# Modulated two-layer forward pass with attention, recurrent mixers and gated feed-forward

A Trainium2 kernel in raw Bass, and a series of changes to it. Each change is traced through the code, then its result is given.

The kernel runs eight GEMMs in sequence, with attention and convolution steps interleaved into `ab` and recurrent steps into `cd`. Weight chunks stream through a ring of four slots: the sync engine loads them, the scalar engine makes the high part, the vector engine and pool make the low part, and the tensor engine multiplies both. Half 0 of a body accumulates in banks 0 to 3 and half 1 in banks 4 to 7, so that one set can be read while the other is filled. Modulation vectors are built beside this: the vector engine adds weighted chunks, pool folds two partial accumulators, and the tensor engine reduces the result. Counting semaphores such as `chunk_used`, `tile_out`, `mod_added`, `mod_folded` and `mod_reduced` order all of it.

## The inputs

The reference program's inputs, by name, type and shape:

~~~text
x: float32 [1, 256, 2048]
c: float32 [1, 2048]
mod_w: float32 [2, 2048, 12288]
mod_b: float32 [2, 12288]
norm_mix_g: float32 [2, 2048]
norm_ffn_g: float32 [2, 2048]
ffn_w1: float32 [2, 2048, 5632]
ffn_w3: float32 [2, 2048, 5632]
ffn_w2: float32 [2, 5632, 2048]
ab_w_in: float32 [1, 2048, 6144]
ab_conv_w: float32 [1, 3, 1024]
ab_w_out: float32 [1, 2048, 2048]
cd_w_in: float32 [1, 2048, 6152]
cd_gate_b: float32 [1, 8]
rg_conv_w: float32 [1, 4, 1024]
rg_conv_b: float32 [1, 1024]
rg_wa: float32 [1, 8, 128, 128]
rg_ba: float32 [1, 1024]
rg_wx: float32 [1, 8, 128, 128]
rg_bx: float32 [1, 1024]
rg_lambda: float32 [1, 1024]
cd_w_out: float32 [1, 2048, 2048]
final_norm_g: float32 [2048]
~~~

## The kernel

This version passes the check below. Parts that the changes do not touch are left out, as marked.

~~~python
from contextlib import ExitStack
import concourse.bass as bass
from concourse import mybir
F32 = mybir.dt.float32
F32R = mybir.dt.float32r
ALU = mybir.AluOpType
ACT = mybir.ActivationFunctionType
AX = mybir.AxisListType
P = 128
T = 256
D = 2048
KD = D // P
FFN = 5632
KF = FFN // P
HEADS_A = 8
HEADS_D = 4
TILES_D = 2
CHUNK_K = 2
GROUP = 4
RING = 4
MOD_GROUPS = 48
MOD_CHUNKS = KD // CHUNK_K
EPS = 1e-6
VECTORS = {}
# ... lines 25 to 29 left out
N_VECTORS = _at
TABLES = {}
# ... lines 32 to 34 left out
    _at += _n
N_TABLES = _at
class Gemm:
    def __init__(self, kind, ktiles, mods, loop=None, after=None, drained=False, fed=None):
        self.kind, self.bodies, self.mods, self.loop = kind, len(mods), mods, loop
        self.n = ktiles // CHUNK_K
        self.before = after if not drained else None
        self.fed = fed
        self.begins = after is None
        self.drained = drained
        self.quad0 = after.quad0 + after.bodies * after.n // 2 if after else 0
        self.tile0 = after.tile0 + after.bodies * 2 * GROUP if after else 0
        self.group0 = after.group0 + sum(after.mods) if after else 8
    def parts(self):
        lo, hi = self.loop or (self.bodies, self.bodies)
        return [*range(lo), *([(lo, hi)] if self.loop else []), *range(hi, self.bodies)]
    def m(self, i):
        return self.mods[i] if isinstance(i, int) else self.mods[self.loop[0]]
    def offset(self, half):
        return (half * self.n) % RING
    def quads(self, i, half):
        return self.quad0 + i * (self.n // 2) + (half * self.n - self.offset(half)) // RING
    def tiles(self, i, half):
        return self.tile0 + i * (2 * GROUP) + half * GROUP
    def groups(self, i, half):
        m = self.m(i)
        inside = half * (m // 2)
        if isinstance(i, int):
            return self.group0 + sum(self.mods[:i]) + inside
        lo = self.loop[0]
        return self.group0 + sum(self.mods[:lo]) + (i - lo) * m + inside
    def mod_chunk(self, i, half, j):
        m = self.m(i)
        if m == 1 and self.begins and isinstance(i, int) and i == 0:
            return (0, j) if half else None
        if m == 1 and j % 2 == 1:
            return 0, half * 4 + j // 2
        if m == 2 and j < MOD_CHUNKS:
            return 0, j
        if m == 4 and j < 8:
            return 0, j
        if m == 4 and 12 <= j < 20:
            return 1, j - 12
        return None
    def mod_add(self, i, half, j):
        if self.drained and isinstance(i, int) and i == 0:
            return (0, j) if half else None
        return self.mod_chunk(i, half, j)
    def reduced_after(self, i, half, j):
        m = self.m(i)
        if (m == 1 and half == 1 and j == 6) or (m == 2 and j == min(8, self.n - 2)) or (m == 4 and j == 8):
            return 0
        if m == 4 and j == 20:
            return 1
        return None
    def carries(self, i, half):
        return self.m(i) in (2, 4) or (self.m(i) == 1 and half == 1)
# ... lines 92 to 112 left out
def wait(eng, sem, value):
    if not isinstance(value, int) or value > 0:
        eng.wait_ge(sem, value)
def trunk(nc, x_t, weights, mod_weights, vectors, tables, distances, futures, gate_b, rg_w, out_t):
    ab, ab_out, up0, down0, cd, cd_out, up1, down1 = plan()
    gemms = (ab, ab_out, up0, down0, cd, cd_out, up1, down1)
    with ExitStack() as ctx:
        def sb(name, shape, dt=F32):
            return ctx.enter_context(nc.sbuf_tensor(name, shape, dt))
        def sem(name):
            return ctx.enter_context(nc.semaphore(name))
# ... lines 124 to 141 left out
        with nc.sbuf_tensor("mixer", [P, 2 * KF, T], F32) as mixer:
            pass
        hidden = sb("hidden", [P, KF, 2, T], F32R)
        bank = [ctx.enter_context(nc.psum_tensor(f"bank{b}", [P, 512], F32)) for b in range(8)]
# ... lines 146 to 230 left out
        def v(name):
            a, b = VECTORS[name]
            return vec[:, a:b]
        def t(name):
            a, b = TABLES[name]
            return tab[:, a:b]
# ... lines 237 to 255 left out
        def tiles(a, b):
            return mixer[:, a:b, :]
        def flat(a, b):
            return mixer[:, a:b, :].rearrange("p a t -> p (a t)")
        V_A = 16
# ... lines 261 to 268 left out
        Q_D, K_D, V_D, G_RG, OG = 8, 16, 24, 32, 40
# ... lines 270 to 284 left out
        def chunk_low(gm, i, half, j):
            jj = j + gm.offset(half)
            q = gm.quads(i, half) + jj // RING
            return low_ready_pool if jj % 2 else low_ready, q * (RING // 2) + jj % RING // 2 + 1
        RESIDUALS = {ab_out: 0, down0: 1, cd_out: 2, down1: 3}
# ... lines 290 to 299 left out
        def accumulator(acc, k):
            return acc[:, k] if acc is mod_acc else acc[:, k * 2:k * 2 + 2].rearrange("p a t -> p (a t)")
        def square_bank(n):
            return bank[5] if n == 0 else bank[0]
        def idle(half, n):
            return bank[4 * (1 - half) + n]
# ... lines 306 to 310 left out
        def _(sp):
# ... lines 312 to 330 left out
            def first_half():
                for q in range(4):
                    if q:
                        for j in range(MOD_CHUNKS):
                            load_mod(2 * q, j)
                    for j in (2 * q, 2 * q + 1):
                        load_raw(ab, 0, 0, j)
                    for j in range(MOD_CHUNKS):
                        load_mod(2 * q + 1, j)
            def body(gm, i):
                for half in range(2):
                    if gm is ab and isinstance(i, int) and (i, half) == (0, 0):
                        first_half()
                        continue
                    for j in range(gm.n):
                        m = gm.mod_chunk(i, half, j)
                        if m:
                            load_mod(gm.groups(i, half) + m[0], m[1])
                        load_raw(gm, i, half, j)
                        if gm is cd and (i, half, j) == (0, 0, 3):
                            sp.wait_ge(tile_out, gm.tile0)
                            sp.wait_ge(square_sum, 3)
                            sp.dma_start(flat(56, 64), rg_w).then_inc(rg_landed, 16)
                            sp.dma_start(gate_flat[:, 0:904], futures).then_inc(futures_landed, 16)
# ... lines 355 to 362 left out
            for a, b in parts:
                sp.wait_ge(normalised, b)
                sp.dma_start(out_view[:, a:b], tiles(a, b)).then_inc(out_landed, 16)
            sp.wait_ge(out_landed, 16 * len(parts))
        @block.gpsimd
        def _(pool):
            def split(gm, i, half, j, ready=low_ready_pool):
                jj = j + gm.offset(half)
                s = jj % RING
                pool.wait_ge(high_ready, gm.quads(i, half) * RING + jj + 1)
                nc.gpsimd.tensor_tensor(low[:, s], raw[:, s], high[:, s].bitcast(F32),
                                        ALU.subtract).then_inc(ready, 1)
            def fold(group, acc=mod_acc):
                pool.wait_ge(mod_added, (group + 1) * MOD_CHUNKS)
                a = accumulator(acc, 0)
                nc.gpsimd.tensor_tensor(a, a, accumulator(acc, 1), ALU.add).then_inc(mod_folded, 1)
            def first_half():
                for q in range(4):
                    fold(2 * q, cross)
                    split(ab, 0, 0, 2 * q, low_ready)
                    split(ab, 0, 0, 2 * q + 1)
                    fold(2 * q + 1, summed)
                    if q == 0:
                        pool.wait_ge(inverse_ready, 1)
                        for k in range(KD):
                            nc.gpsimd.tensor_tensor(mixer[:, k], x[:, k], inv_rms[:, 0],
                                                    ALU.mult).then_inc(normed_ready, 1)
            def body(gm, i):
                for half in range(2):
                    if gm is ab and isinstance(i, int) and (i, half) == (0, 0):
                        first_half()
                        continue
                    for j in range(gm.n):
                        jj = j + gm.offset(half)
                        if jj % 2:
                            split(gm, i, half, j)
                        m = gm.mod_add(i, half, j)
                        if m and m[1] == MOD_CHUNKS - 1:
                            fold(gm.groups(i, half) + m[0])
            for gm in gemms:
                for part in gm.parts():
                    if isinstance(part, int):
                        body(gm, part)
                    else:
                        with pool.Fori(*part) as i:
                            body(gm, i)
        @block.scalar
        def _(act):
            steps = [0]
            def link(ins):
                steps[0] += 1
                ins.then_inc(act_step, 1)
                act.wait_ge(act_step, steps[0])
# ... lines 416 to 421 left out
            def copy_cross(gm, i, half, f):
                wait(act, tile_out, gm.tiles(i, half) + f - GROUP + 1)
                nc.scalar.copy(cross[:, f], bank[4 * half + f][:, T:2 * T]).then_inc(cross_copied, 1)
            def after_tile(gm, i, half, f):
                if gm.kind == "swiglu" and half == 0:
                    act.wait_ge(tile_out, gm.tiles(i, 0) + f + 1)
                    nc.scalar.activation(gate[:, f], gate[:, f], ACT.Silu).then_inc(gate_ready, 1)
                elif gm.kind == "swiglu":
# ... lines 430 to 441 left out
            def first_half():
                for q in range(4):
                    for j in (2 * q, 2 * q + 1):
                        split_high(ab, 0, 0, j)
                    for j in (2 * q, 2 * q + 1):
                        feed(ab, j)
            def body(gm, i):
                for half in range(2):
                    before, _ = gm.previous(i, half)
                    first = isinstance(i, int) and (i, half) == (0, 0)
                    if first and gm is ab:
                        first_half()
                        continue
                    for j in range(gm.n):
                        if first and gm.fed is not None and j >= RING:
                            feed(gm, j)
                        if not (first and j < RING and prefilled(gm)):
                            split_high(gm, i, half, j)
                        if fed_by(gm, i, half) and j >= RING:
                            feed(fed_by(gm, i, half), j - RING)
                        if before and 2 <= j < 2 + GROUP:
                            if j == 2:
                                act.wait_ge(chunk_used, gm.quads(i, half) * RING + gm.offset(half))
                            copy_cross(*before, j - 2)
                        if before and 3 <= j < 3 + GROUP:
                            after_tile(*before, j - 3)
                        if gm in (ab, cd) and isinstance(i, int):
                            mixer_step(gm, 2 * i + half, half, j)
                        if gm is cd_out and first and j == 5:
                            act.wait_ge(tile_out, cd_out.tile0)
                            nc.scalar.activation(tiles(OG + 4, OG + 8), tiles(OG + 4, OG + 8),
                                                 ACT.Sigmoid).then_inc(og_ready, 1)
# ... lines 474 to 531 left out
            def mixer_step(gm, n, half, j):
                if gm is ab:
                    attention_step(n, half, j)
                else:
                    layer1_step(n, half, j)
            def attention_step(n, half, j):
# ... lines 538 to 543 left out
                if 7 <= n <= 10 and j == 7:
                    for h in (2 * (n - 7), 2 * (n - 7) + 1):
                        act.wait_ge(probs_turned, h + 1)
                        wait(act, heads_out, h - 1)
                        nc.scalar.copy(probs_t(h), idle(half, h % 2)[:, 0:384]).then_inc(probs_stored, 1)
                if 6 <= n <= 9 and j == 6:
                    act.wait_ge(tables_landed, 48)
# ... lines 551 to 553 left out
                if 6 <= n <= 9 and j == 7:
                    for h in (2 * (n - 6), 2 * (n - 6) + 1):
                        act.wait_ge(scores_max, h + 1)
                        for q, (a, b) in enumerate(((0, 128), (128, 384))):
                            c = 2 * h + q
                            nc.scalar.activation(probs(h)[:, a:b], probs(h)[:, a:b], ACT.Exp, bias=small[:, c:c + 1],
                                                 accum_out=small[:, 16 + c:17 + c]).then_inc(probs_exp, 1)
                if 8 <= n <= 11 and j == 1:
                    for h in (2 * (n - 8), 2 * (n - 8) + 1):
                        act.wait_ge(heads_out, h + 1)
                        nc.scalar.copy(mixer[:, h], idle(1 - half, h % 2)[:, 0:T]).then_inc(heads_stored, 1)
            def rg_gates(gs, half):
                for g, b in gs:
                    act.wait_ge(rg_products, g + 1)
                    for q, (name, at) in enumerate((("rg_ba", 72), ("rg_bx", 80))):
                        nc.scalar.activation(mixer[:, at + g], idle(half, b)[:, q * T:q * T + T], ACT.Sigmoid,
                                             bias=v(name)[:, g:g + 1]).then_inc(rg_sigmoid, 1)
            def layer1_step(n, half, j):
                if (n, j) == (0, 6):
                    nc.scalar.activation(gates_w[:, :, 0], w_gates, ACT.Copy).then_inc(gates_high, 1)
                if (n, j) == (1, 7):
                    act.wait_ge(gates_done, 1)
                    nc.scalar.copy(gate_cross, idle(half, 0)[0:16, T:2 * T]).then_inc(gates_copied, 1)
                if (n, j) == (2, 1):
                    link(nc.scalar.activation(small[:, 40:48], v("rg_lambda"), ACT.Abs))
                    nc.scalar.activation(small[:, 40:48], small[:, 40:48], ACT.Exp, scale=-1.0).then_inc(lam_exp, 1)
                if (n, j) == (2, 3):
                    act.wait_ge(lam_exp1, 1)
                    nc.scalar.activation(small[:, 48:56], small[:, 40:48], ACT.Ln).then_inc(lam_log, 1)
                if (n, j) == (3, 0):
                    act.wait_ge(f_rows, 1)
                    link(nc.scalar.activation(row(2), row(1), ACT.Abs))
                    nc.scalar.activation(row(2), row(2), ACT.Exp, scale=-1.0).then_inc(f_exp, 1)
                if (n, j) == (3, 2):
                    act.wait_ge(f_exp1, 1)
                    nc.scalar.activation(row(2), row(2), ACT.Ln).then_inc(f_log, 1)
                if (n, j) == (3, 6):
                    act.wait_ge(m_rows, 1)
                    nc.scalar.activation(row(3), row(2), ACT.Exp, scale=-1.0).then_inc(m_exp, 1)
                if (n, j) == (4, 7):
                    rg_gates(((0, 0), (1, 1), (2, 2)), half)
                if (n, j) == (5, 7):
                    rg_gates(((3, 0), (4, 1), (5, 2)), half)
                if (n, j) == (6, 0):
                    rg_gates(((6, 0), (7, 1)), 1 - half)
                if n in (6, 7) and j == 7:
                    for h in (2 * (n - 6), 2 * (n - 6) + 1):
                        act.wait_ge(w_minus, h + 1)
                        nc.scalar.activation(decay(h), decay(h), ACT.Exp, scale=-1.0).then_inc(w_exp, 1)
                if (n, j) == (7, 1):
                    act.wait_ge(log_a_ready, 1)
                    link(nc.scalar.activation(tiles(0, 8), tiles(72, 80), ACT.Exp))
                    nc.scalar.activation(tiles(72, 80), tiles(72, 80), ACT.Tanh, scale=-1.0).then_inc(a_ready, 1)
# ... lines 607 to 619 left out
                if (n, j) == (10, 6):
                    act.wait_ge(tile_out, cd.tiles(5, 0))
                    nc.scalar.activation(tiles(G_RG, G_RG + 8), tiles(G_RG, G_RG + 8),
                                         ACT.Gelu_apprx_tanh).then_inc(gelu_ready, 1)
                if (n, j) == (11, 6):
                    act.wait_ge(tile_out, cd.tiles(5, 1))
                    nc.scalar.activation(tiles(OG, OG + 4), tiles(OG, OG + 4), ACT.Sigmoid).then_inc(og_ready, 1)
            act.wait_ge(vectors_landed, 16)
# ... lines 628 to 648 left out
        def _(dve):
            steps = [0]
            def link(ins):
                steps[0] += 1
                ins.then_inc(dve_step, 1)
                dve.wait_ge(dve_step, steps[0])
# ... lines 655 to 658 left out
                    return
                dve.wait_ge(high_ready, gm.quads(i, half) * RING + jj + 1)
                nc.vector.tensor_tensor(low[:, s], raw[:, s], high[:, s].bitcast(F32),
                                        ALU.subtract).then_inc(low_ready, 1)
            def add_mod(group, j, acc=mod_acc):
                s = j % RING
                dve.wait_ge(mod_landed[s], group * 32 + 16 * (j // RING + 1))
                for k in range(CHUNK_K):
                    w, cs = mod_raw[:, s, k], cond[:, 2 * j + k:2 * j + k + 1]
                    a = accumulator(acc, k)
                    if j == 0:
                        ins = nc.vector.tensor_scalar(a, w, cs, None, ALU.mult)
                    else:
                        if k == 0:
                            dve.wait_ge(mod_added, group * MOD_CHUNKS + j)
                        ins = nc.vector.scalar_tensor_tensor(a, w, cs, a, ALU.mult, ALU.add)
                ins.then_inc(mod_added, 1)
            def store_mod(group, b):
                dve.wait_ge(mod_reduced, group + 1)
                nc.vector.tensor_tensor(mod[:, bass.ds(group * 4, 4)], b[:, 0:4],
                                        v("mod_b")[:, bass.ds(group * 4, 4)], ALU.add).then_inc(mod_ready, 1)
            def first_half():
                for q in range(5):
                    for j in range(2 * MOD_CHUNKS):
                        if q < 4:
                            group = 2 * q + j // MOD_CHUNKS
                            if j % MOD_CHUNKS == 0:
                                wait(dve, mod_reduced, group - 1)
                            add_mod(group, j % MOD_CHUNKS, (cross, summed)[group % 2])
                        if (q, j) == (0, 12):
                            inverse(0, inverse_ready)
                        if q == 0:
                            continue
                        if j == 2:
                            for group in (2 * q - 2, 2 * q - 1):
                                store_mod(group, bank[6 + group % 2])
                            dve.wait_ge(mod_ready, 2 * q)
                            scale, at = mod[:, 8 * q - 8:8 * q - 4], slice(4 * q - 4, 4 * q)
                            nc.vector.scalar_tensor_tensor(norm_gain[:, at], scale, 1.0, gain[:, 0, at],
                                                           ALU.add, ALU.mult).then_inc(gain_ready, 1)
                            dve.wait_ge(gain_ready, q)
                            dve.wait_ge(normed_ready, 4 * q)
                            for k in range(4 * q - 4, 4 * q):
                                ins = nc.vector.tensor_scalar(mixer[:, 48 + k], mixer[:, k], norm_gain[:, k:k + 1],
                                                              shift_column(ab, k), ALU.mult, ALU.add)
                            link(ins)
                        if j in (3, 4):
                            for k in range(4 * q - 4 + 2 * (j - 3), 4 * q - 2 + 2 * (j - 3)):
                                dve.wait_ge(feed_high, k + 1)
                                nc.vector.tensor_tensor(acts[:, k, 1], mixer[:, 48 + k], acts[:, k, 0].bitcast(F32),
                                                        ALU.subtract).then_inc(feed_low, 1)
                dve.wait_ge(low_ready, MOD_CHUNKS // 2)
            def tile_done(gm, i, half, f):
                tile = gm.tiles(i, half) + f
                dve.wait_ge(cross_copied, tile + 1)
                main = bank[4 * half + f][:, 0:T]
                if gm.kind == "store":
                    nc.vector.tensor_tensor(mixer[:, bass.ds(i * 8 + 4 * half + f, 1)],
                                            cross[:, f:f + 1], main.rearrange("p (a t) -> p a t", a=1),
                                            ALU.add).then_inc(tile_out, 1)
                elif gm.kind == "residual":
                    layer = 0 if gm in (ab_out, down0) else 1
                    gates = mod_part(layer, 2 if gm in (ab_out, cd_out) else 5)
                    nc.vector.tensor_tensor(summed[:, f], cross[:, f], main, ALU.add).then_inc(tile_out, 1)
                    dve.wait_ge(tile_out, tile + 1)
                    n = i * 8 + 4 * half + f
                    nc.vector.scalar_tensor_tensor(x[:, n], summed[:, f], gates[:, n:n + 1], x[:, n],
                                                   ALU.mult, ALU.add).then_inc(x_updated, 1)
                elif half == 0:
                    nc.vector.tensor_tensor(gate[:, f], cross[:, f], main, ALU.add).then_inc(tile_out, 1)
                else:
                    h0 = 0 if gm is up0 else KF
                    wait(dve, hidden_high, h0 + (i - 1) * GROUP + f + 1)
                    nc.vector.tensor_tensor(summed[:, f], cross[:, f], main, ALU.add).then_inc(tile_out, 1)
                    dve.wait_ge(tile_out, tile + 1)
                    dve.wait_ge(gate_ready, h0 + i * GROUP + f + 1)
                    nc.vector.tensor_tensor(summed[:, f], summed[:, f], gate[:, f],
                                            ALU.mult).then_inc(hidden_ready, 1)
# ... lines 737 to 754 left out
                    ins.then_inc(squares_added, 1)
            def body(gm, i):
                for half in range(2):
                    groups = gm.groups(i, half)
                    before, carried = gm.previous(i, half)
                    first = isinstance(i, int) and (i, half) == (0, 0)
                    if first and gm is ab:
                        first_half()
                        continue
                    fetch = 0 if gm is ab and isinstance(i, int) and i >= 3 else 2
                    for j in range(gm.n):
                        if first and gm.fed is not None and j >= RING:
                            feed(gm, j)
                        if not (first and j < RING and prefilled(gm)):
                            split_low(gm, i, half, j)
                        if fed_by(gm, i, half) and j >= RING:
                            feed(fed_by(gm, i, half), j - RING)
                        if j == fetch and carried:
                            store_mod(groups - 1, idle(1 - half, 3))
                        if j == 12 and gm.m(i) == 4:
                            store_mod(groups, idle(half, 3))
                        if before and 2 <= j < 2 + GROUP:
                            tile_done(*before, j - 2)
                        if before and 4 <= j < 4 + GROUP:
                            after_tile(*before, j - 4)
                        m = gm.mod_add(i, half, j)
                        if m:
                            if m[1] == 0:
                                dve.wait_ge(mod_reduced, groups + m[0])
                            add_mod(groups + m[0], m[1])
                        if gm in (ab, cd) and isinstance(i, int):
                            mixer_step(gm, 2 * i + half, half, j)
                        if first and gm is ab_out and j in (0, 1):
                            conv_tile(6 + j)
                        if first and gm is ab_out and j == 5:
                            dve.wait_ge(tile_out, ab_out.tile0)
                            link(nc.vector.tensor_tensor(tiles(76, 80), tiles(76, 80), tiles(44, 48), ALU.mult))
                            nc.vector.tensor_copy(small[:, 94:95], small[:, 95:96]).then_inc(conv_ready, 1)
                        if first and gm is cd_out and j == 5:
                            gate_heads(1)
            def gemm(gm):
                if prefilled(gm):
                    inverse(norms[gm][0])
# ... lines 798 to 810 left out
            def drain(gm, following=None):
# ... lines 812 to 821 left out
                if following:
                    n, layer, part = norms[following]
                    dve.wait_ge(mod_ready, (layer * 6 + part + 2) * 4)
                    link(nc.vector.scalar_tensor_tensor(norm_gain[:], mod_part(layer, part + 1), 1.0,
                                                        gain[:, n], ALU.add, ALU.mult))
            def inverse(n, ready=None):
                dve.wait_ge(rms_ready, n + 1)
                ins = nc.vector.reciprocal(inv_rms[:, 0], rms)
                if ready:
                    ins.then_inc(ready, 1)
                else:
                    link(ins)
# ... lines 834 to 841 left out
            def feed(gm, j):
                if gm in norms:
                    for k in (2 * j, 2 * j + 1):
                        if k + 2 < KD:
                            normed(k + 2)
                        low_part(gm, k)
                else:
                    dve.wait_ge(feed_high, KD * gm.fed + 2 * j + 2)
                    nc.vector.tensor_tensor(acts[:, 2 * j:2 * j + 2, 1], y_pair(gm, j),
                                            acts[:, 2 * j:2 * j + 2, 0].bitcast(F32),
                                            ALU.subtract).then_inc(feed_low, 2)
            def mixer_step(gm, n, half, j):
                if gm is ab:
                    attention_step(n, half, j)
                    conv_step(n, j)
                else:
                    layer1_step(n, half, j)
            def attention_step(n, half, j):
                if 6 <= n <= 9 and j == 7:
                    pair = (2 * (n - 6), 2 * (n - 6) + 1)
                    for h in pair:
# ... lines 863 to 869 left out
                        nc.vector.reduce_max(small[:, 2 * h + 1:2 * h + 2], p[:, 128:384], AX.X,
                                             negate=True).then_inc(scores_max, 1)
                    for h in pair:
                        p = probs(h)
# ... lines 874 to 877 left out
                        nc.vector.tensor_scalar(p[:, 128:384], p[:, 128:384], small[:, 33 + 2 * h:34 + 2 * h],
                                                None, ALU.mult).then_inc(probs_ready, 1)
            def conv_tile(g):
                u, y = mixer[:, 64 + g], mixer[:, 72 + g]
                link(nc.vector.tensor_scalar(y, u, taps[:, g, 2:3], None, ALU.mult))
                link(nc.vector.scalar_tensor_tensor(y[:, 1:T], u[:, 0:T - 1], taps[:, g, 1:2], y[:, 1:T],
                                                    ALU.mult, ALU.add))
                link(nc.vector.scalar_tensor_tensor(y[:, 2:T], u[:, 0:T - 2], taps[:, g, 0:1], y[:, 2:T],
                                                    ALU.mult, ALU.add))
            def conv_step(n, j):
                if (n, j) == (8, 6):
                    dve.wait_ge(tile_out, ab.tiles(4, 0))
                    link(nc.vector.tensor_tensor(tiles(64, 68), tiles(24, 28), tiles(28, 32), ALU.mult))
                if n == 10 and j < 4:
                    conv_tile(j)
                if (n, j) == (10, 6):
                    dve.wait_ge(tile_out, ab.tiles(4, 1))
                    nc.vector.tensor_tensor(tiles(72, 76), tiles(72, 76), tiles(32, 36), ALU.mult).then_inc(conv_ready, 1)
                if (n, j) == (11, 6):
                    dve.wait_ge(tile_out, ab.tiles(5, 1))
                    link(nc.vector.tensor_tensor(tiles(68, 72), tiles(36, 40), tiles(40, 44), ALU.mult))
                if (n, j) == (11, 7):
                    conv_tile(4)
                    conv_tile(5)
            def rg_conv_tile(g):
                u, y = mixer[:, g], mixer[:, 64 + g]
                link(nc.vector.tensor_scalar(y, u, rtaps[:, g, 3:4], v("rg_conv_b")[:, g:g + 1], ALU.mult, ALU.add))
                for k in range(2, -1, -1):
                    s = 3 - k
                    ins = nc.vector.scalar_tensor_tensor(y[:, s:T], u[:, 0:T - s], rtaps[:, g, k:k + 1], y[:, s:T],
                                                         ALU.mult, ALU.add)
                    if k:
                        link(ins)
                    else:
                        ins.then_inc(rg_conv_ready, 1)
            def gate_heads(q):
                dve.wait_ge(og_ready, q + 1)
                dve.wait_ge(head_done, 2 * q + 2)
                y = tiles(Q_D + 4 * q, Q_D + 4 * q + 4)
                nc.vector.tensor_tensor(y, y, tiles(OG + 4 * q, OG + 4 * q + 4), ALU.mult).then_inc(mlstm_y_ready, 1)
            def layer1_step(n, half, j):
                if (n, j) == (0, 7):
                    dve.wait_ge(gates_high, 1)
                    nc.vector.tensor_tensor(gates_w[:, :, 1], w_gates, gates_w[:, :, 0].bitcast(F32),
                                            ALU.subtract).then_inc(gates_split, 1)
                if (n, j) == (1, 7):
                    dve.wait_ge(gates_copied, 1)
                    nc.vector.tensor_tensor(gate_sums, gate_cross, idle(half, 0)[0:16, 0:T],
                                            ALU.add).then_inc(gates_summed, 1)
                if (n, j) == (2, 2):
                    dve.wait_ge(lam_exp, 1)
                    nc.vector.tensor_scalar(small[:, 40:48], small[:, 40:48], 1.0, None, ALU.add).then_inc(lam_exp1, 1)
                if (n, j) == (2, 4):
                    link(nc.vector.tensor_scalar(small[:, 32:40], v("rg_lambda"), -1.0, 0.0, ALU.mult, ALU.max))
                    dve.wait_ge(lam_log, 1)
                    link(nc.vector.tensor_tensor(small[:, 32:40], small[:, 32:40], small[:, 48:56], ALU.add))
                    link(nc.vector.tensor_scalar(small[:, 32:40], small[:, 32:40], -8.0, None, ALU.mult))
                if (n, j) == (2, 7):
                    dve.wait_ge(gates_rows, 1)
                    link(nc.vector.tensor_scalar(row(0), idle(half, 0)[0:4, 0:T], gbias[0:4, 0:1], None, ALU.add))
                    nc.vector.tensor_scalar(row(1), idle(half, 0)[0:4, T:2 * T], gbias[0:4, 1:2], None,
                                            ALU.add).then_inc(f_rows, 1)
                if (n, j) == (3, 1):
                    dve.wait_ge(f_exp, 1)
                    nc.vector.tensor_scalar(row(2), row(2), 1.0, None, ALU.add).then_inc(f_exp1, 1)
                if (n, j) == (3, 3):
                    dve.wait_ge(f_log, 1)
# ... lines 945 to 947 left out
                    link(nc.vector.tensor_tensor_scan(row(1), row(0), row(0), 0.0, ALU.max, ALU.max))
                    nc.vector.tensor_tensor(row(2), row(3), row(1), ALU.add).then_inc(m_rows, 1)
                if n == 2 and j >= 6:
                    dve.wait_ge(tile_out, cd.tiles(1, 0))
                    rg_conv_tile(j - 6)
                if n == 3 and j % 2 == 0:
# ... lines 954 to 956 left out
                if (n, j) == (5, 1):
                    dve.wait_ge(a_turned, 1)
                    nc.vector.tensor_copy(small[:, 80:88], idle(1 - half, 3)[:, 0:8]).then_inc(a_stored, 1)
                if (n, j) == (6, 4):
                    dve.wait_ge(rg_sigmoid, 16)
# ... lines 962 to 1023 left out
            gemm(down1)
            drain(down1)
            inverse(final_norm)
            for k in range(KD):
                nc.vector.scalar_tensor_tensor(mixer[:, k], x[:, k], gain[:, final_norm, k:k + 1], inv_rms[:, 0],
                                               ALU.mult, ALU.mult).then_inc(normalised, 1)
        @block.tensor
        def _(pe):
            def sum_mod(group, b, acc=mod_acc):
                pe.wait_ge(mod_folded, group + 1)
                a = accumulator(acc, 0)
                for f in range(4):
                    ins = pe.matmul(b[:, f:f + 1], a[:, f * P:f * P + P], ones[:, 0:1], start=True, stop=True)
                ins.then_inc(mod_reduced, 1)
            def multiply(gm, half, j, k, f):
                operand = hidden if gm in (down0, down1) else acts
                kt, s, b = CHUNK_K * j + k, (j + gm.offset(half)) % RING, bank[4 * half + f]
                wl, wh = low[:, s, k, f * P:f * P + P], high[:, s, k, f * P:f * P + P]
                last = kt == CHUNK_K * gm.n - 1
                if last:
                    pe.matmul(b[:, T:2 * T], wl, operand[:, kt, 0], start=False, stop=False)
                ins = pe.matmul(b[:], wh, operand[:, kt].rearrange("p a t -> p (a t)"),
                                start=(kt == 0), stop=last)
                if not last:
                    ins = pe.matmul(b[:, T:2 * T], wl, operand[:, kt, 0], start=False, stop=False)
                return ins
# ... lines 1050 to 1052 left out
                    pe.wait_ge(*chunk_low(gm, i, half, j))
                for f in range(GROUP):
                    for j in js:
                        for k in range(CHUNK_K):
                            ins = multiply(gm, half, j, k, f)
                        if f == GROUP - 1:
                            ins.then_inc(chunk_used, 1)
                    if f < GROUP - 1:
                        ins.then_inc(tile_multiplied, 1)
            def keep_warm(b, times):
                for _ in range(times):
                    pe.matmul(b[:, 0:T], ident, t("ones"), start=True, stop=True)
            def first_half():
                for q in range(4):
                    for group in (2 * q, 2 * q + 1):
                        wait(pe, mod_ready, group - 1)
                        if group == 7:
                            pe.wait_ge(mod_added, 8 * MOD_CHUNKS - 2)
                            keep_warm(bank[4], 4)
                        sum_mod(group, bank[6 + group % 2], (cross, summed)[group % 2])
                        if group == 7:
                            keep_warm(bank[4], 3)
                    for j in (2 * q, 2 * q + 1):
                        pe.wait_ge(*chunk_low(ab, 0, 0, j))
                        for k in range(CHUNK_K):
                            pe.wait_ge(feed_low, CHUNK_K * j + k + 1)
                            for f in range(GROUP):
                                ins = multiply(ab, 0, j, k, f)
                        ins.then_inc(chunk_used, 1)
            def body(gm, i):
                for half in range(2):
                    groups = gm.groups(i, half)
                    first = isinstance(i, int) and (i, half) == (0, 0)
                    if first and gm is ab:
                        first_half()
                        pe.wait_ge(rms_ready, 1)
                        pe.wait_ge(mod_ready, 8)
                        continue
                    if gm in (ab, cd) and isinstance(i, int):
                        banks_back(gm, 2 * i + half)
                    if first and gm is cd_out:
                        pe.wait_ge(head_done, HEADS_D)
                    for j in range(gm.n):
                        if is_drained(gm, i, half) and j >= gm.n - 2:
                            if j == gm.n - 2:
                                last_chunks(gm, i, half)
                        else:
                            pe.wait_ge(*chunk_low(gm, i, half, j))
                            if first and gm.fed is None:
                                pe.wait_ge(hidden_low, (0 if gm is down0 else KF) + 2 * j + 2)
                            for k in range(CHUNK_K):
                                if first and gm.fed is not None:
                                    pe.wait_ge(feed_low, KD * gm.fed + CHUNK_K * j + k + 1)
                                for f in range(GROUP):
                                    if j == 0 and k == 0:
                                        wait(pe, tile_out, gm.tiles(i, half) + f - 2 * GROUP + 1)
                                        if f == GROUP - 1:
                                            pe.wait_ge(mod_ready, groups)
                                    ins = multiply(gm, half, j, k, f)
                            ins.then_inc(chunk_used, 1)
                        if gm in (ab, cd) and isinstance(i, int):
                            if j == 3:
                                wait(pe, tile_out, gm.tiles(i, half))
                            mixer_step(gm, 2 * i + half, half, j)
                        r = gm.reduced_after(i, half, j)
                        if r is not None:
                            pe.wait_ge(tile_out, gm.tiles(i, half))
                            sum_mod(groups + r, idle(half, 3))
            def gemm(gm):
                for part in gm.parts():
                    if isinstance(part, int):
                        body(gm, part)
                    else:
                        with pe.Fori(*part) as i:
                            body(gm, i)
            def norm(n):
                pe.wait_ge(tile_out, (ab_out, down0, cd_out, down1)[n - 1].tiles(1, 1))
                keep_warm(bank[1], 3)
                pe.wait_ge(squares_added, n * (KD - 1))
                pe.matmul(square_bank(n)[:, 0:T], mean, square_acc, start=True, stop=False)
                pe.wait_ge(x_squared, 4 + n * KD)
                pe.matmul(square_bank(n)[:, 0:T], mean, square[:, (KD - 1) % 2], start=False,
                          stop=True).then_inc(square_sum, 1)
                if n != final_norm:
                    keep_warm(bank[1], 6)
            def turn_values(first_tile, b, dst):
                for q in range(4):
                    src = mixer[:, first_tile + 4 * (b % 2) + q, P * (b // 2):P * (b // 2) + P]
                    ins = pe.transpose(dst[:, q * P:q * P + P], src, ident)
                ins.then_inc(v_turned, 1)
            def banks_back(gm, n):
                if gm is ab:
                    if n == 7:
                        pe.wait_ge(v_stored, 4)
# ... lines 1147 to 1155 left out
            def mixer_step(gm, n, half, j):
                if gm is ab:
                    attention_step(n, half, j)
                else:
                    layer1_step(n, half, j)
# ... lines 1161 to 1286 left out
AB_ORDER = [0, 1, 2, 3, 4, 5, 8, 10, 6, 9, 11, 7]
CD_ORDER = [0, 1, 4, 5, 6, 7, 8, 9, 2, 3, 10, 11]
FIRST_MODS = [4, 0, 5, 1, 6, 2, 7, 3]
def kernel(**inputs):
# ... lines 1291 to 1294 left out
    def columns(vector):
        return vector.reshape(-1, 128).T
# ... lines 1297 to 1342 left out
    args = [nc.dram_tensor(k, w.shape, F32, kind="ExternalInput").ap() for k, w in arrays.items()]
    out = nc.dram_tensor("out_t", (D, T), F32, kind="ExternalOutput").ap()
# ... lines 1345 to 1348 left out
~~~

## The check

Each version is built for the chip and then run in the instruction-level simulator with its race detector on. The run must end, and the outputs must be finite and agree with the reference within bounds. A version can fail by a data race (a PSUM bank conflict among them), a semaphore race, a deadlock, NaN or inf, wrong values, a read of memory that it has not written, or a refusal by the build. The simulator fills memory that was never written with NaN and refuses most reads of bytes that still belong to an earlier tile.

## Change 1, to the kernel above

~~~diff
--- before.py
+++ after.py
@@ -573,7 +573,7 @@
                     nc.scalar.activation(gates_w[:, :, 0], w_gates, ACT.Copy).then_inc(gates_high, 1)
                 if (n, j) == (1, 7):
                     act.wait_ge(gates_done, 1)
-                    nc.scalar.copy(gate_cross, idle(half, 0)[0:16, T:2 * T]).then_inc(gates_copied, 1)
+                    nc.scalar.copy(small[:, 0:32], idle(half, 0)[:, 0:32]).then_inc(gates_copied, 1)
                 if (n, j) == (2, 1):
                     link(nc.scalar.activation(small[:, 40:48], v("rg_lambda"), ACT.Abs))
                     nc.scalar.activation(small[:, 40:48], small[:, 40:48], ACT.Exp, scale=-1.0).then_inc(lam_exp, 1)
@@ -594,7 +594,7 @@
                     rg_gates(((0, 0), (1, 1), (2, 2)), half)
                 if (n, j) == (5, 7):
                     rg_gates(((3, 0), (4, 1), (5, 2)), half)
-                if (n, j) == (6, 0):
+                if (n, j) == (6, 2):
                     rg_gates(((6, 0), (7, 1)), 1 - half)
                 if n in (6, 7) and j == 7:
                     for h in (2 * (n - 6), 2 * (n - 6) + 1):
@@ -665,7 +665,7 @@
                 dve.wait_ge(mod_landed[s], group * 32 + 16 * (j // RING + 1))
                 for k in range(CHUNK_K):
                     w, cs = mod_raw[:, s, k], cond[:, 2 * j + k:2 * j + k + 1]
-                    a = accumulator(acc, k)
+                    a = acc[:, k] if acc is mod_acc else acc[:, k * 2:k * 2 + 2].rearrange("p a t -> p (a t)")
                     if j == 0:
                         ins = nc.vector.tensor_scalar(a, w, cs, None, ALU.mult)
                     else:
@@ -679,6 +679,8 @@
                                         v("mod_b")[:, bass.ds(group * 4, 4)], ALU.add).then_inc(mod_ready, 1)
             def first_half():
                 for q in range(5):
+                    if q == 1:
+                        inverse(0)
                     for j in range(2 * MOD_CHUNKS):
                         if q < 4:
                             group = 2 * q + j // MOD_CHUNKS
~~~

This change makes the scalar engine copy 32 columns into `small` in place of `gate_cross`, moves the last `rg_gates` call to step (6, 2), inlines `accumulator` in `add_mod`, and adds `inverse(0)` at `q == 1`. Two things are to be checked: whether `gate_cross` is written before the vector engine adds it into `gate_sums`, and whether the added write of `inv_rms` is ordered after the `pool` engine's reads.

The removed line was the scalar engine's copy of `idle(half, 0)[0:16, T:2 * T]` into `gate_cross`. Its replacement writes `small[:, 0:32]` and still raises `gates_copied`, so at (1, 7) the vector engine passes its wait and adds a `gate_cross` that this copy no longer fills. That fault lies in `cd`, four GEMMs behind `ab`.

In `first_half` the vector engine runs `inverse(0, inverse_ready)` at (0, 12). Pool runs `fold(1, summed)`, which needs `mod_added` at 16, and after `pool.wait_ge(inverse_ready, 1)` issues 16 products that read `inv_rms[:, 0]`. The sixteenth `add_mod` is the vector engine's last work of `q == 0`.

Right behind it stands the new `inverse(0)`. Its wait, `rms_ready` at 1, was already met. It writes `inv_rms[:, 0]` and raises `dve_step`, which no pool line awaits, and `normed_ready` is not consulted until `j == 2`. Write and reads are unordered, a data race met long before `cd`. Both reciprocals take the same `rms`, so the rewrite stores the same values again.

Verdict: it fails with a data race.

Result: the version failed with a data race.

~~~text
RaceCondition: Single-core race (core 0)
READ(mixer) without proper synchronization with prior op WRITE(mixer) which is DVE instruction #35, but this READ is only synchronized with DVE instructions through #34.
Prior Instruction I-6229 : DVE Reciprocal wait:S[rms_ready]>=1 out=[dt.float32@mixer_set+8448:[[22528, 128], [1, 256]]] in=[dt.float32@mixer_set+8192:[[22528, 128], [1, 256]]]  update:S[dve_step]++1
Current Instruction I-2284 :  PL TensorTensor wait:S[inverse_ready]>=1 out=[dt.float32@mixer_set:[[22528, 128], [1, 256]]] in=[dt.float32@x_set:[[4096, 128], [1, 256]], dt.float32@mixer_set+8448:[[22528, 128], [1, 256]]] op=AluOpType.mult  update:S[normed_ready]++1
~~~

## Change 2, to the kernel above

~~~diff
--- before.py
+++ after.py
@@ -888,7 +888,7 @@
                 if (n, j) == (8, 6):
                     dve.wait_ge(tile_out, ab.tiles(4, 0))
                     link(nc.vector.tensor_tensor(tiles(64, 68), tiles(24, 28), tiles(28, 32), ALU.mult))
-                if n == 10 and j < 4:
+                if n == 9 and j < 4:
                     conv_tile(j)
                 if (n, j) == (10, 6):
                     dve.wait_ge(tile_out, ab.tiles(4, 1))
@@ -896,9 +896,9 @@
                 if (n, j) == (11, 6):
                     dve.wait_ge(tile_out, ab.tiles(5, 1))
                     link(nc.vector.tensor_tensor(tiles(68, 72), tiles(36, 40), tiles(40, 44), ALU.mult))
-                if (n, j) == (11, 7):
-                    conv_tile(4)
-                    conv_tile(5)
+                if n == 11 and j >= 6:
+                    conv_tile(4 + 2 * (j - 6))
+                    conv_tile(5 + 2 * (j - 6))
             def rg_conv_tile(g):
                 u, y = mixer[:, g], mixer[:, 64 + g]
                 link(nc.vector.tensor_scalar(y, u, rtaps[:, g, 3:4], v("rg_conv_b")[:, g:g + 1], ALU.mult, ALU.add))
@@ -920,10 +920,11 @@
                     dve.wait_ge(gates_high, 1)
                     nc.vector.tensor_tensor(gates_w[:, :, 1], w_gates, gates_w[:, :, 0].bitcast(F32),
                                             ALU.subtract).then_inc(gates_split, 1)
-                if (n, j) == (1, 7):
+                if (n, j) == (2, 0):
                     dve.wait_ge(gates_copied, 1)
-                    nc.vector.tensor_tensor(gate_sums, gate_cross, idle(half, 0)[0:16, 0:T],
-                                            ALU.add).then_inc(gates_summed, 1)
+                    g4 = small[:, 0:32].rearrange("p (s b n) -> p s b n", s=2, b=2)
+                    nc.vector.tensor_tensor(small[:, 64:80].rearrange("p (s n) -> p s n", s=2), g4[:, :, 0],
+                                            g4[:, :, 1], ALU.add).then_inc(gates_summed, 1)
                 if (n, j) == (2, 2):
                     dve.wait_ge(lam_exp, 1)
                     nc.vector.tensor_scalar(small[:, 40:48], small[:, 40:48], 1.0, None, ALU.add).then_inc(lam_exp1, 1)
@@ -1030,10 +1031,16 @@
         @block.tensor
         def _(pe):
             def sum_mod(group, b, acc=mod_acc):
-                pe.wait_ge(mod_folded, group + 1)
-                a = accumulator(acc, 0)
+                if acc is mod_acc:
+                    pe.wait_ge(mod_folded, group - 7)
+                    parts = [acc[:, 0]]
+                else:
+                    pe.wait_ge(mod_added, (group + 1) * MOD_CHUNKS)
+                    parts = [acc[:, k * 2:k * 2 + 2].rearrange("p a t -> p (a t)") for k in range(CHUNK_K)]
                 for f in range(4):
-                    ins = pe.matmul(b[:, f:f + 1], a[:, f * P:f * P + P], ones[:, 0:1], start=True, stop=True)
+                    for n, a in enumerate(parts):
+                        ins = pe.matmul(b[:, f:f + 1], a[:, f * P:f * P + P], ones[:, 0:1],
+                                        start=(n == 0), stop=(n == len(parts) - 1))
                 ins.then_inc(mod_reduced, 1)
             def multiply(gm, half, j, k, f):
                 operand = hidden if gm in (down0, down1) else acts
~~~

This change moves several `conv_tile` calls, takes the gate sum from `small[:, 0:32]` into `small[:, 64:80]`, and gives `sum_mod` a two-part sum and new waits. Two things are to be checked: whether the gate sum's source and destination are those the scalar copy fills and later readers use, and whether `sum_mod`'s waits and operands agree with the `fold` calls that pool still issues.

At step (1, 7) the scalar engine still writes `gate_cross` and raises `gates_copied`. The vector engine waits for that count at (2, 0) but reads `small[:, 0:32]`, and it stores into `small[:, 64:80]` in place of `gate_sums`. The count guards a buffer that the sum does not read. This fault sits in `cd`.

In the `first_half` of `ab`, pool still issues `fold(2 * q, cross)`. For group 0 it waits for `mod_added` at 8, then overwrites `accumulator(cross, 0)`, which is `cross[:, 0:2]`, with the sum of both parts. `sum_mod` for group 0 now waits for the same `mod_added` at 8, and its matmul with `n == 0` reads `cross[:, 0:2]`. The wait on `mod_folded` remains only in the `mod_acc` branch.

One increment releases both engines, and nothing orders the fold's write against the matmul's read. Read early, the parts count once; read after the fold, `cross[:, 2:4]` is counted twice. This data race arises at group 0, before `cd` begins.

Verdict: it fails with a data race.

Result: the version failed with a data race.

~~~text
RaceCondition: Single-core race (core 0)
READ(cross) without proper synchronization with prior op WRITE(cross) which is Pool instruction #6, but this READ is only synchronized with Pool instructions through #4.
Prior Instruction I-2276 :  PL TensorTensor wait:S[mod_added]>=8 out=[dt.float32@cross_set:[[1024, 128], [1, 512]]] in=[dt.float32@cross_set:[[1024, 128], [1, 512]], dt.float32@cross_set+512:[[1024, 128], [1, 512]]] op=AluOpType.add  update:S[mod_folded]++1
Current Instruction I-10062 :  PE Matmult wait:S[mod_added]>=8 out=[dt.float32@bank6_set:[[512, 128], [1, 1]]] in=[dt.float32@tab_set+128:[[512, 128], [1, 1]], dt.float32@cross_set:[[1024, 128], [1, 128]]] start_tensor_calc=True stop_tensor_calc=False tile_size=(128, 128) tile_position=(0, 0) 
~~~

## Change 3, to the kernel above

~~~diff
--- before.py
+++ after.py
@@ -41,7 +41,6 @@
         self.before = after if not drained else None
         self.fed = fed
         self.begins = after is None
-        self.drained = drained
         self.quad0 = after.quad0 + after.bodies * after.n // 2 if after else 0
         self.tile0 = after.tile0 + after.bodies * 2 * GROUP if after else 0
         self.group0 = after.group0 + sum(after.mods) if after else 8
@@ -76,10 +75,6 @@
         if m == 4 and 12 <= j < 20:
             return 1, j - 12
         return None
-    def mod_add(self, i, half, j):
-        if self.drained and isinstance(i, int) and i == 0:
-            return (0, j) if half else None
-        return self.mod_chunk(i, half, j)
     def reduced_after(self, i, half, j):
         m = self.m(i)
         if (m == 1 and half == 1 and j == 6) or (m == 2 and j == min(8, self.n - 2)) or (m == 4 and j == 8):
@@ -396,7 +391,7 @@
                         jj = j + gm.offset(half)
                         if jj % 2:
                             split(gm, i, half, j)
-                        m = gm.mod_add(i, half, j)
+                        m = gm.mod_chunk(i, half, j)
                         if m and m[1] == MOD_CHUNKS - 1:
                             fold(gm.groups(i, half) + m[0])
             for gm in gemms:
@@ -761,7 +756,7 @@
                     if first and gm is ab:
                         first_half()
                         continue
-                    fetch = 0 if gm is ab and isinstance(i, int) and i >= 3 else 2
+                    fetch = 0 if (gm is ab and isinstance(i, int) and i >= 3) or (gm is ab_out and first) else 2
                     for j in range(gm.n):
                         if first and gm.fed is not None and j >= RING:
                             feed(gm, j)
@@ -777,15 +772,15 @@
                             tile_done(*before, j - 2)
                         if before and 4 <= j < 4 + GROUP:
                             after_tile(*before, j - 4)
-                        m = gm.mod_add(i, half, j)
+                        m = gm.mod_chunk(i, half, j)
                         if m:
                             if m[1] == 0:
                                 dve.wait_ge(mod_reduced, groups + m[0])
                             add_mod(groups + m[0], m[1])
                         if gm in (ab, cd) and isinstance(i, int):
                             mixer_step(gm, 2 * i + half, half, j)
-                        if first and gm is ab_out and j in (0, 1):
-                            conv_tile(6 + j)
+                        if first and gm is ab_out and j in (3, 4):
+                            conv_tile(3 + j)
                         if first and gm is ab_out and j == 5:
                             dve.wait_ge(tile_out, ab_out.tile0)
                             link(nc.vector.tensor_tensor(tiles(76, 80), tiles(76, 80), tiles(44, 48), ALU.mult))
@@ -888,9 +883,10 @@
                 if (n, j) == (8, 6):
                     dve.wait_ge(tile_out, ab.tiles(4, 0))
                     link(nc.vector.tensor_tensor(tiles(64, 68), tiles(24, 28), tiles(28, 32), ALU.mult))
-                if n == 10 and j < 4:
-                    conv_tile(j)
-                if (n, j) == (10, 6):
+                if n == 10 and j in (5, 6):
+                    conv_tile(2 * (j - 5))
+                    conv_tile(2 * (j - 5) + 1)
+                if (n, j) == (10, 7):
                     dve.wait_ge(tile_out, ab.tiles(4, 1))
                     nc.vector.tensor_tensor(tiles(72, 76), tiles(72, 76), tiles(32, 36), ALU.mult).then_inc(conv_ready, 1)
                 if (n, j) == (11, 6):
~~~

This change replaces `mod_add` with `mod_chunk`, fetches the carried modulation at step 0 of `ab_out`, and moves six `conv_tile` calls and one product later. Two things are to be checked: whether `load_mod`, `add_mod` and `fold` take the same chunks in an order whose waits can all be met, and whether each `conv_tile` finishes before the product on its tiles and the `conv_ready` increment for them.

The sync engine calls `load_mod` with `gm.mod_chunk(i, half, j)`, and `add_mod` and `fold` now take the same function. With `m == 1`, body 0 of `ab` aside, it yields `half * 4 + j // 2` at odd `j`: chunks 0 to 3 at steps 1, 3, 5, 7 of half 0, and 4 to 7 at those steps of half 1. `fold` is issued at chunk 7, where the eighth `add_mod` brings `mod_added` to `(group + 1) * MOD_CHUNKS`, the value it awaits. At step 0 of `ab_out`, `store_mod(groups - 1, ...)` waits for `mod_reduced` at `groups`, and chunk 0 waits for the same number. That sum belongs to the preceding body and stands ahead of the `ab_out` matmuls, so no circle closes. In body 0 of a drained GEMM chunk 0 now waits in half 0 in place of half 1, but again for the sum of an earlier body, which the tensor engine issues ahead of that GEMM's matmuls.

Every operation in `conv_tile` goes through `link`. Tiles 0 to 3 run at steps 5 and 6 of `n == 10`, from inputs linked at (8, 6), and the product on `tiles(72, 76)` follows at step 7. Tiles 4 and 5 stay at (11, 7). Tiles 6 and 7 run at steps 3 and 4 of `ab_out`, ahead of the product at step 5. Each `conv_ready` increment follows its four tiles.

Verdict: it passes the check.

Result: the version passed the check.

## Change 4, on top of change 3

~~~diff
--- before.py
+++ after.py
@@ -1062,12 +1062,7 @@
                 for q in range(4):
                     for group in (2 * q, 2 * q + 1):
                         wait(pe, mod_ready, group - 1)
-                        if group == 7:
-                            pe.wait_ge(mod_added, 8 * MOD_CHUNKS - 2)
-                            keep_warm(bank[4], 4)
                         sum_mod(group, bank[6 + group % 2], (cross, summed)[group % 2])
-                        if group == 7:
-                            keep_warm(bank[4], 3)
                     for j in (2 * q, 2 * q + 1):
                         pe.wait_ge(*chunk_low(ab, 0, 0, j))
                         for k in range(CHUNK_K):
@@ -1122,15 +1117,11 @@
                         with pe.Fori(*part) as i:
                             body(gm, i)
             def norm(n):
-                pe.wait_ge(tile_out, (ab_out, down0, cd_out, down1)[n - 1].tiles(1, 1))
-                keep_warm(bank[1], 3)
                 pe.wait_ge(squares_added, n * (KD - 1))
                 pe.matmul(square_bank(n)[:, 0:T], mean, square_acc, start=True, stop=False)
                 pe.wait_ge(x_squared, 4 + n * KD)
                 pe.matmul(square_bank(n)[:, 0:T], mean, square[:, (KD - 1) % 2], start=False,
                           stop=True).then_inc(square_sum, 1)
-                if n != final_norm:
-                    keep_warm(bank[1], 6)
             def turn_values(first_tile, b, dst):
                 for q in range(4):
                     src = mixer[:, first_tile + 4 * (b % 2) + q, P * (b // 2):P * (b // 2) + P]
~~~

This change removes the `keep_warm` matmuls from `first_half` and `norm`, together with the `mod_added` and `tile_out` waits in front of them. Two things are to be checked: whether `squares_added` alone orders the `norm` matmul into `square_bank(n)` after the last reads of that bank, and whether `sum_mod` for group 7 still starts only after its accumulator is folded.

`square_bank(n)` is `bank[0]` for n of 1 and above. The last GEMM tile there is body 1, half 0, `f == 0`, index 8 of 16. In `tile_done` the vector engine waits for `cross_copied`, so the scalar engine's read is over; it then reads `main` and itself waits for `tile_out` before updating `x`. Until then only eight tiles of `x` are updated, so at most eight squares can be summed. `norm` waits for `n * (KD - 1)`, fifteen per norm, raised by the vector engine, whose queue is strictly in order. The count is therefore reached only after both reads of `bank[0]`. The removed `tile_out` wait stood ahead of writes to `bank[1]` that are gone too.

For group 7, `sum_mod` waits for `mod_folded` at 8. Pool's `first_half` issues exactly eight folds, and `fold(7, summed)` waits for `mod_added` at 64. The removed wait asked for `8 * MOD_CHUNKS - 2`, which is 62, a lower count that the fold already implies. The accumulator is complete when the four matmuls read it.

Verdict: it passes the check.

Result: the version passed the check.

## Change 5, to the kernel above

~~~diff
--- before.py
+++ after.py
@@ -1059,19 +1059,11 @@
                             ins.then_inc(chunk_used, 1)
                     if f < GROUP - 1:
                         ins.then_inc(tile_multiplied, 1)
-            def keep_warm(b, times):
-                for _ in range(times):
-                    pe.matmul(b[:, 0:T], ident, t("ones"), start=True, stop=True)
             def first_half():
                 for q in range(4):
                     for group in (2 * q, 2 * q + 1):
                         wait(pe, mod_ready, group - 1)
-                        if group == 7:
-                            pe.wait_ge(mod_added, 8 * MOD_CHUNKS - 2)
-                            keep_warm(bank[4], 4)
                         sum_mod(group, bank[6 + group % 2], (cross, summed)[group % 2])
-                        if group == 7:
-                            keep_warm(bank[4], 3)
                     for j in (2 * q, 2 * q + 1):
                         pe.wait_ge(*chunk_low(ab, 0, 0, j))
                         for k in range(CHUNK_K):
@@ -1126,15 +1118,11 @@
                         with pe.Fori(*part) as i:
                             body(gm, i)
             def norm(n):
-                pe.wait_ge(tile_out, (ab_out, down0, cd_out, down1)[n - 1].tiles(1, 1))
-                keep_warm(bank[1], 3)
                 pe.wait_ge(squares_added, n * (KD - 1))
                 pe.matmul(square_bank(n)[:, 0:T], mean, square_acc, start=True, stop=False)
                 pe.wait_ge(x_squared, 4 + n * KD)
                 pe.matmul(square_bank(n)[:, 0:T], mean, square[:, (KD - 1) % 2], start=False,
                           stop=True).then_inc(square_sum, 1)
-                if n != final_norm:
-                    keep_warm(bank[1], 6)
             def turn_values(first_tile, b, dst):
                 for q in range(4):
                     src = mixer[:, first_tile + 4 * (b % 2) + q, P * (b // 2):P * (b // 2) + P]
~~~

This change deletes `keep_warm`, its calls in `first_half` and `norm`, and the `mod_added` and `tile_out` waits that preceded them. Two things are to be checked: whether the remaining waits in `norm` keep its first matmul from writing `square_bank(n)` before the last tile there has been read, and whether no later matmul depends on what the removed ones left in `bank[1]` or `bank[4]`.

`norm` writes `bank[0]` for n of 1 and above. Its last readers are the scalar copy of columns `T:2 * T` and the vector add over `main` for body 1, half 0, `f == 0`, where `i * 8 + 4 * half + f` is 8. That add follows `dve.wait_ge(cross_copied, tile + 1)` and precedes `dve.wait_ge(tile_out, tile + 1)`, so later vector instructions start with both reads done. `squares_added` is raised by vector instructions, fifteen per norm. Only eight tiles of `x` precede index 8, so the fifteenth increment comes from behind it, and `pe.wait_ge(squares_added, n * (KD - 1))` covers both reads.

`keep_warm` wrote `b[:, 0:T]` from constants, and no printed line reads that product. After `first_half`, the next GEMM matmul on `bank[4]` is half 1 at `kt == 0`; a GEMM's tile in `bank[1]` opens the same way. It covers `b[:]` with `start=(kt == 0)`. The Trainium skill's page "PSUM — Partial Sum Buffer" states that such a first matmul clears the bank's written bits and overwrites its output, so nothing older is added. The removed `mod_added` wait, for 62, is implied by the wait of `sum_mod` for `mod_folded` at 8, since `fold(7, summed)` itself waits for 64.

Verdict: it passes the check.

Result: the version passed the check.
